# A change to a kernel

A Trainium2 kernel in raw Bass. Each change is traced through the code before it is run; then its result is given, and at the end why.

## The inputs

From the reference program:

~~~python
D_MODEL = 1024
BATCH = 1
SEQ = 512
DEPTH = 1
DEC_BATCH = 8
DEC_SEQ = 1
PAST_LEN = 2048
PAGE_SIZE = 128
HEAD_DIM = 64
MIX_WIDTH = D_MODEL
SGU_GROUPS = (MIX_WIDTH // 2) // HEAD_DIM
ATT_HEADS = (MIX_WIDTH // 2) // HEAD_DIM
SGU_WIDTH = SGU_GROUPS * HEAD_DIM
ATT_WIDTH = ATT_HEADS * HEAD_DIM
PROJ_COLS = 2 * SGU_WIDTH + 3 * ATT_WIDTH
CHUNK = 128
BLOCK = 128
DILATED_PATTERNS = ((128, 1), (512, 4), (2048, 16))
MAX_WINDOW = 2048
ROPE_THETA = 10000.0
N_EXPERT_GROUPS = 4
EXPERTS_PER_GROUP = 8
N_EXPERTS = N_EXPERT_GROUPS * EXPERTS_PER_GROUP
EXPERT_TOP_K = 2
D_EXPERT = 128
EPS = 1e-6
kernel_name = "hybrid_sgu_dilated_attn_hmoe_step"
_drawn_inputs = setup_inputs
def setup_inputs(seed: int = 0) -> dict:
    key = jax.random.key(seed)
    ks = jax.random.split(key, 20)
    f32 = jnp.float32
    nrm = lambda k, shape, scale: jax.random.normal(k, shape, f32) * scale
    buf = min(MAX_WINDOW, PAST_LEN)
    return {
        "x_prompt": nrm(ks[0], (BATCH, SEQ, D_MODEL), 1.0),
        "x_sample": nrm(ks[1], (DEC_BATCH, DEC_SEQ, D_MODEL), 1.0),
        "cache_win_k": nrm(ks[2], (DEPTH, DEC_BATCH, buf, ATT_HEADS, HEAD_DIM), 1.0),
        "cache_win_v": nrm(ks[3], (DEPTH, DEC_BATCH, buf, ATT_HEADS, HEAD_DIM), 1.0),
        "ln1_g": 1.0 + nrm(ks[4], (DEPTH, D_MODEL), 0.02),
        "w_in": nrm(ks[5], (DEPTH, D_MODEL, PROJ_COLS), D_MODEL ** -0.5),
        "sgu_norm_g": 1.0 + nrm(ks[6], (DEPTH, SGU_GROUPS, HEAD_DIM), 0.02),
        "sgu_w": nrm(ks[7], (DEPTH, SGU_GROUPS, CHUNK, CHUNK), CHUNK ** -0.5),
        "sgu_b": 1.0 + nrm(ks[8], (DEPTH, SGU_GROUPS, CHUNK), 0.02),
        "w_out": nrm(ks[9], (DEPTH, MIX_WIDTH, D_MODEL), MIX_WIDTH ** -0.5),
        "ln2_g": 1.0 + nrm(ks[10], (DEPTH, D_MODEL), 0.02),
        "w_router_group": nrm(ks[11], (DEPTH, D_MODEL, N_EXPERT_GROUPS), D_MODEL ** -0.5),
        "b_router_group": nrm(ks[12], (DEPTH, N_EXPERT_GROUPS), 0.01),
        "w_router_expert": nrm(ks[13], (DEPTH, D_MODEL, N_EXPERTS), D_MODEL ** -0.5),
        "b_router_expert": nrm(ks[14], (DEPTH, N_EXPERTS), 0.01),
        "w_gate": nrm(ks[15], (DEPTH, N_EXPERTS, D_MODEL, D_EXPERT), D_MODEL ** -0.5),
        "w_up": nrm(ks[16], (DEPTH, N_EXPERTS, D_MODEL, D_EXPERT), D_MODEL ** -0.5),
        "w_down": nrm(ks[17], (DEPTH, N_EXPERTS, D_EXPERT, D_MODEL), D_EXPERT ** -0.5),
        "lnf_g": 1.0 + nrm(ks[18], (D_MODEL,), 0.02),
    }
def setup_inputs(seed=0):
    import zlib
    import numpy as np
    out = dict(_drawn_inputs(seed))
    spreads = {}
    factors = {'sgu_norm_g': 2.786, 'ln2_g': 2.704, 'b_router_expert': 5.683, 'lnf_g': 2.908}
    for name, (base, spread) in spreads.items():
        noise = np.random.default_rng([zlib.crc32(name.encode()), seed]).standard_normal(out[name].shape)
        drawn = base * np.exp(spread * noise) if base else spread * noise
        out[name] = __import__('jax').numpy.asarray(drawn.astype(out[name].dtype))
    for name, factor in factors.items():
        out[name] = (out[name] * factor).astype(out[name].dtype)
    return out
~~~

## The kernel

This version passes the check below. Parts that the changes do not touch are left out, as marked.

~~~python
from contextlib import ExitStack
import numpy as np
import concourse.bass as bass
from concourse import mybir
F32 = mybir.dt.float32
I32 = mybir.dt.int32
F16 = mybir.dt.float16
ALU = mybir.AluOpType
ACT = mybir.ActivationFunctionType
AX = mybir.AxisListType.X
P = 128
D = 1024
KD = D // P
SEQ = 512
NS = 8
NT = SEQ // P + 1
HEADS, HD = 8, 64
W = HEADS * HD
PAST = 2048
DILATIONS = (1, 4, 16)
NPAT = len(DILATIONS)
# ... lines 22 to 46 left out
C_BIND = C_HM + HEADS
C_BINDT = C_BIND + NS
C_BIND4 = C_BINDT + NS * HEADS
# ... lines 50 to 52 left out
def constants():
# ... lines 54 to 81 left out
    bh = np.arange(NS * HEADS)
    for part in range(2):
        c[part * NS * HEADS + bh, C_HM + bh % HEADS] = 1
        c[part * NS * HEADS + bh, C_BIND + bh // HEADS] = 1
    c[bh // HEADS, C_BINDT + bh] = 1
    c[r, C_BIND4 + r // 64 * 4 + r % 32 // HEADS] = 1
# ... lines 88 to 91 left out
UNITS += [("mix", j) for j in range(4)]
# ... lines 93 to 97 left out
GROUP_AT = {"u": 0, "va": W, "q": 2 * W, "k": 3 * W, "v": 4 * W}
W_ORDER = ["q", "k", "va", "v", "u"]
def evacuated(n):
    scalar = UNITS[n][0] in BY_SCALAR
    return scalar, sum((u[0] in BY_SCALAR) == scalar for u in UNITS[:n + 1])
TURNS = [("h", 2 * t + c) for t in range(NT) for c in range(2)]
TURNS += [("q", t) for t in range(NT - 1)] + [("k", t) for t in range(NT - 1)]
TURNS += [("sgu", t) for t in range(NT)]
TURNS += [("h2", 2 * t + c) for t in range(NT) for c in range(2)]
TURN_BANK = [n % 2 for n in range(TURNS.index(("sgu", 0)))] + [1] * (NT - 1)
TURN_BANK += [n % 2 for n in range(len(TURNS) - len(TURN_BANK))]
TURN = {u: n for n, u in enumerate(TURNS)}
SPLIT = ("h", "sgu")
def turned_out(n):
    split = TURNS[n][0] in SPLIT
    return split, sum((u[0] in SPLIT) == split for u in TURNS[:n + 1])
LAST_ORDER = [NT - 1] + list(range(NT - 1))
TASKS = [(i, h) for i in range(4) for h in range(HEADS)]
TWOS = [(i, c) for i in range(4) for c in range(HEADS // 2)]
FILL = []
# ... lines 118 to 125 stand in the diff
    total, upto = sum(COST[kind] for kind, t, part in FILL), 0
    pieces = []
    for piece in FILL:
        if sum(ROOM[:n]) * total <= upto * sum(ROOM) < sum(ROOM[:n + 1]) * total:
            pieces.append(piece)
        upto += COST[piece[0]]
    return pieces
def finished_in(n):
    return [(kind, t) for kind, t, part in fill_of(n) if kind == "mix" or kind != "pv" and part == KD - 1]
SPLIT_AFTER = {at + i: (group, i) for group, at in ((4, 5), (5, 13)) for i in range(PIECES)}
TURN_AFTER = {28: ("sgu", 0), 29: ("sgu", 1), 30: ("sgu", 2), 31: ("sgu", 3)}
def build(nc, x_prompt, x_sample, cache_k, cache_v, ln1_g, w_in, sgu_g, sgu_wt, sgu_w, sgu_bt, sgu_b,
          w_out, ln2_g, w_router, b_router, w_gate, w_up, w_down, lnf_g, const,
          y_prompt, y_sample, k_prompt, v_prompt, k_sample, v_sample, sgu_v_sample):
    h2_dram = nc.dram_tensor("h2_rows", (ROWS, D), F32, kind="Internal").ap()
    q_dram = nc.dram_tensor("sample_q", (NS, W), F32, kind="Internal").ap()
    y2_dram = nc.dram_tensor("expert_rows", (2 * ROWS, D), F32, kind="Internal").ap()
    with ExitStack() as ctx:
# ... lines 144 to 148 left out
        hflat = sb("tokens_split", [P, KD * (SEQ + NS)])
        wflat = sb("weights_split", [P, 2 * KD * W])
        mid = sb("middle", [P, 4096 + 3072 + KD * P + 512])
# ... lines 152 to 159 left out
        sT = sb("sT", [P, NPAT, NS * HEADS])
        wr = sb("wr", [P, KD, NG + NE])
        gcol = sb("gcol", [P, KD])
# ... lines 163 to 168 left out
        def cut(base, at, *shape):
            n = int(np.prod(shape))
# ... lines 171 to 177 left out
        h2T, gv = cut(mid, 7168, KD, P), mid[:, 8192:8704]
# ... lines 179 to 184 left out
        hm2, bind2 = small[:, o:o + HEADS], small[:, o + HEADS:o + HEADS + NS]
        hm, bind = hm2[0:NS * HEADS], bind2[0:NS * HEADS]
        bindT = small[0:NS, o + HEADS + NS:o + HEADS + NS + NS * HEADS]
# ... lines 188 to 191 left out
        qn = cut(big, 4608, 2, W)
        qs = cut(big, 5632, W)
        kn = cut(big, 6144, NT, W)
        vn = cut(big, 8704, NT, W)
        kring = cut(big, 11264, 2, NPAT, W)
        prod = cut(big, 14336, NPAT, W)
        ptm = cut(big, 11264, NPAT, 2, 160)
        ptm_own = ptm.rearrange("p a g (b s) -> p a g b s", b=4)[:, :, :, :, 0:HEADS]
        masked = cut(big, 12800, W)
        diag = cut(big, 13312, NS * HEADS)[0:NS * HEADS]
        own = cut(big, 13376, NS * HEADS)[0:NS]
        attT = big[:, 15872:17920].bitcast(F16).rearrange("p (a c n) -> p a c n", a=2, c=4)
        sqt = cut(big, 17920, W)
        hbuf = cut(big, 15872, 2, D)
        vv = cut(big, 18432, NT, W)
        uu = cut(big, 20992, NT, W)
        cos = cut(big, 23552, NT, HD)
        sin = cut(big, 23552 + NT * HD, NT, HD)
        bcol = cut(big, 24192, HEADS)
        w00 = cut(big, 24200, HEADS)[0:NS]
        b0 = cut(big, 24208, HEADS)[0:NS]
        ew = big[:, :].rearrange("p (s m e n) -> p s m e n", s=4, m=3, e=2)
        hT = hflat[:, :].bitcast(F16).rearrange("p (a k n) -> p a k n", a=2, k=KD)
        wg = wflat[:, :].bitcast(F16).rearrange("p (s a k n) -> p s a k n", s=2, a=2, k=KD)
        pieces_a = [cut(vring, 1024 * i, 2, W) for i in range(3)] + [cut(mid, 7168, 2, W)]
        pieces_b = [cut(big, 4608 + 1024 * i, 2, W) for i in range(PIECES)]
# ... lines 218 to 224 left out
        xT = cut(hflat, 2048, 2, KD, P)
        sp_sb = cut(att, 0, 4, 512)
        pt_sb = cut(att, 2048, 2, 512)
        qb = cut(att, 3072, 2, 512)
        rtmp = cut(att, 0, W)
        vr = cut(vring, 0, 2, NPAT, W)
        h2n = cut(vring, 0, 2, D)
        x_sampleT = sT.rearrange("p a b -> p (a b)")[:, 0:KD * NS].rearrange("p (k b) -> p k b", k=KD)
        wt = h2T
        gvb = gv[:, 0:W]
        sall = gv[0:NS * HEADS, 0:NPAT * P + 1]
        at = [0]
        def route(*shape):
            n = int(np.prod(shape))
# ... lines 239 to 278 left out
        kq_in = [sem(f"keys_and_q_in{i}") for i in range(2)]
# ... lines 280 to 286 left out
        q_ready, k_ready = sem("q_ready"), sem("k_ready")
# ... lines 288 to 291 left out
        prods, sums = sem("prods"), sem("sums")
# ... lines 293 to 313 left out
        out_k, out_v, out_s, y_out = sem("out_k"), sem("out_v"), sem("out_s"), sem("y_out")
# ... lines 315 to 320 left out
        gate_v = [w[0].rearrange("e (p k) f -> p e (k f)", k=KD) for w in (w_gate, w_up)]
# ... lines 322 to 340 left out
        def _(sp):
            sp.dma_start(x[:, 0, :], xp[0]).then_inc(x_in[0], 16)
            sp.dma_start(x[:, 1, :], xp[1]).then_inc(x_in[1], 16)
            def load_w(n):
                if n == 4:
                    sp.wait_ge(self_s, 1)
                    sp.wait_ge(tp_ready, TURN[("k", NT - 2)] + 1)
                    sp.wait_ge(out_k, 32)
                elif n >= 1:
                    sp.wait_ge(w_split, PIECES * n)
                if n < 5:
                    at = GROUP_AT[W_ORDER[n]]
                    src = w_in_v[:, :, at:at + W]
                else:
                    src = w_out_v[:, :, (n - 5) * W:(n - 4) * W]
                for i, dst in enumerate(pieces(n)):
# ... lines 357 to 363 stand in the diff
            def load_q(b):
                sp.dma_start(qb[:, b % 2, :], q_dram[b].partition_broadcast(P)).then_inc(kq_in[b % 2], 16)
            def load_v(n):
                b, g = n // 2 + 4 * (n % 2), n % 2
                if n >= 2:
                    sp.wait_ge(sample_pv, n // 2)
                for p_, dil in enumerate(DILATIONS):
                    src = cache_v[0, b, PAST - P * dil:PAST:dil].rearrange("j h d -> j (h d)")
                    sp.dma_start(vr[:, g, p_, :], src).then_inc(v_in[g], 16)
            load_w(0)
            for t in range(2, NT - 1):
                sp.dma_start(x[:, t, :], xp[t]).then_inc(x_in[t], 16)
            sp.dma_start(x[0:NS, NT - 1, :], xs).then_inc(x_in[NT - 1], 16)
            sp.dma_start(cos[:, :, :], const[:, C_ROPE:C_ROPE + NT * HD].rearrange("p (t n) -> p t n", t=NT)).then_inc(rope_in, 16)
            sp.dma_start(sin[:, :, :], const[:, C_ROPE + NT * HD:C_LTRI].rearrange("p (t n) -> p t n", t=NT)).then_inc(rope_in, 16)
            load_k(0)
            load_w(1)
            load_k(1)
            sp.dma_start(gvb, sgu_g.partition_broadcast(P)).then_inc(gv_in, 16)
            sp.dma_start(mask, const[:, C_MASK:C_MASK + 4 * P]).then_inc(mask_in, 16)
            sp.dma_start(ltri[:, :], const[:, C_LTRI:C_LTRI + P]).then_inc(consts_in, 16)
            sp.dma_start(iota[:, :], const[:, C_IOTA:C_IOTA + TOTAL]).then_inc(consts_in, 16)
            sp.dma_start(small[:, :], const[:, C_M100:C_END]).then_inc(consts_in, 16)
            by_chunk = w_router.rearrange("p k n -> (p k) n").rearrange("(c p) n -> p c n", p=P)
            sp.dma_start(wr[:, :, :], by_chunk).then_inc(consts_in, 16)
            sp.dma_start(gcol[:, :], ln2_g.rearrange("(c p) -> p c", p=P), allow_slow_non_contiguous=True).then_inc(gcol_in, 16)
            sp.dma_start(rbias[:, :], b_router.partition_broadcast(P)).then_inc(consts_in, 16)
            sp.dma_start(bcol[:, :], sgu_bt).then_inc(consts_in, 16)
            sp.dma_start(w00[:, :], sgu_w.partition_broadcast(NS)).then_inc(consts_in, 16)
            sp.dma_start(b0[:, :], sgu_b.partition_broadcast(NS)).then_inc(consts_in, 16)
            load_w(2)
            sp.wait_ge(q_ready, NT)
            sp.dma_start(q_dram, qs[0:NS]).then_inc(q_stored, 16)
# ... lines 397 to 429 stand in the diff
            sp.wait_ge(out_k, 32)
            sp.wait_ge(out_s, 16)
            sp.wait_ge(fin_ready, 1)
            sp.wait_ge(h2w[0], 16)
            whole(1)
            sp.wait_ge(out_v, 32)
            sp.wait_ge(h2w[1], 16)
            whole(3)
            sp.wait_ge(acc_ready, UNIT[("out", 2 * NT - 1)] + 1)
            whole(2)
            whole(4)
            for t in range(NT):
                sp.wait_ge(h2w[t], 16)
            sp.wait_ge(r_done, NT)
            gate_up_load(sp, 5, 1)
            down_load(sp, 5)
# ... lines 446 to 463 left out
                    sp.wait_ge(y_landed[b], 8 * TOTAL)
            for b in range(2):
                sp.wait_ge(y_landed[b], 8 * PAIRS)
            rows = big[:, 0:2 * NT * D].rearrange("p (t k n) -> p t k n", t=NT, k=2)
            for t in LAST_ORDER:
                n = rows_of(t)
                for k in range(2):
                    at = k * ROWS + t * P
                    sp.dma_start(rows[0:n, t, k], y2_dram[at:at + n, :]).then_inc(rows_in[t], 16)
            for i, t in enumerate(LAST_ORDER):
                sp.wait_ge(y_ready, i + 1)
                sp.dma_start(yp[t] if t < NT - 1 else ys, x[0:rows_of(t), t, :]).then_inc(y_out, 16)
            sp.wait_ge(y_out, 16 * NT)
        @block.gpsimd
        def _(pool):
            nc.gpsimd.memset(epsc[:], EPS).then_inc(eps_set, 1)
# ... lines 480 to 497 stand in the diff
                                    pattern=[[0, HEADS], [1, P]], channel_multiplier=-1).then_inc(wt_mask, 1)
            pool.wait_ge(va_ready, NT)
            pool.dma_start(sgu_v_sample.rearrange("a b t h d -> (a b t) (h d)"), vn[0:NS, 4, :]).then_inc(out_s, 16)
            left(pool, ("v", NT - 1))
            pool.dma_start(vp, vv[:, 0:4, :]).then_inc(out_v, 16)
            pool.dma_start(v_sample.rearrange("a b t h d -> (a b t) (h d)"), vv[0:NS, 4, :]).then_inc(out_v, 16)
            for t in range(NT):
                pool.wait_ge(h2_ready, t + 1)
                pool.dma_start(h2_dram[t * P:t * P + rows_of(t), :], h2n[0:rows_of(t), t % 2, :]).then_inc(h2w[t], 16)
            pool.wait_ge(acc_ready, UNIT[("out", 2 * NT - 1)] + 1)
            nc.gpsimd.memset(xg[:, :, :], 0.0).then_inc(zeroed, 1)
            pool.wait_ge(zeroed, 1)
            for t in range(NT):
                pool.wait_ge(h2w[t], 16)
            pool.wait_ge(tab_ready, 1)
            def gather(n, b, first=False):
# ... lines 514 to 552 left out
            for s_, n_ in ((out_k, 32), (out_v, 32), (out_s, 16)):
                pool.wait_ge(s_, n_)
        @block.scalar
        def _(act):
# ... lines 557 to 610 left out
            def copy_unit(unit, dst):
                n = UNIT[unit]
                act.wait_ge(acc_ready, n + 1)
                nc.scalar.activation(dst, acc[n % 2][0:dst.shape[0], 0:W], ACT.Copy, scale=UNDO).then_inc(free_a, 1)
# ... lines 615 to 617 left out
            def va(t):
# ... lines 619 to 622 left out
                z = acc[n % 2][0:rows, 0:W]
# ... lines 624 to 647 left out
                                     scale=H_UP).then_inc(att_high, 1)
            def turn_head(kind, t):
                act.wait_ge(acc_ready, UNIT[("u", t)] + 1)
                turn_split((kind, t), hT[:, 0, 0:4, cols(t)])
            exps(0)
            exps(1)
            copy_unit(("v", 0), vv[:, 0, :])
            for n in range(len(TASKS)):
                if n > 0 and TASKS[n][1] == 0:
                    high_att(TASKS[n][0] - 1)
                copy_pt(n)
                if n + 2 < len(TASKS):
                    exps(n + 2)
                for kind, t in finished_in(n):
                    if kind != "mix":
                        copy_unit((kind, t), (vv if kind == "v" else uu)[0:rows_of(t), t, :])
                if n in SPLIT_AFTER:
# ... lines 665 to 671 stand in the diff
            high_att(NT - 2)
            act.wait_ge(fin_ready, 1)
            nc.scalar.activation(hT[:, 0, 4:8, cols(NT - 1)], fin.rearrange("p (c b) -> p c b", c=4),
                                 ACT.Copy, scale=H_UP).then_inc(fin_high, 1)
            turn_head("sgu", NT - 1)
            for i in range(PIECES):
                split_high(6, i)
            act.wait_ge(h_ready, NT)
            act.dma_start(gain[:, :], ln2_g.partition_broadcast(P)).then_inc(gain_in, 16)
            def square2(t, half):
                n, cols_ = rows_of(t), slice(half * 512, (half + 1) * 512)
                left(act, ("out", 2 * t + half))
                total = stat[0:n, 64 + t:65 + t] if half == 0 else stat[0:n, 16 + t:17 + t]
                nc.scalar.activation(sbk[half][0:n, :], x[0:n, t, cols_], ACT.Square, scale=D ** -0.5,
                                     accum_out=total).then_inc(sq2, 1)
            def root2(t):
                n, v = rows_of(t), stat[0:rows_of(t), 16 + t:17 + t]
# ... lines 689 to 691 left out
            def turn_x2(t, c):
# ... lines 693 to 697 left out
                else:
                    act.wait_ge(acc_ready, UNIT[("mix", 3)] + 1)
# ... lines 700 to 769 left out
        def _(dve):
# ... lines 771 to 799 left out
                                       in1=gain[0:n, :], op0=ALU.mult, op1=ALU.mult).then_inc(h_ready, 1)
            def rope(kind, t):
                u = UNIT[(kind, t)]
                n = rows_of(t)
                dst = kn[0:n, t] if kind == "k" else (qn[0:n, t % 2] if t < NT - 1 else qs[0:n])
                z = acc[u % 2][0:n, 0:W].rearrange("p (h n) -> p h n", h=HEADS)
                d3 = dst.rearrange("p (h n) -> p h n", h=HEADS)
                t3 = rtmp[0:n].rearrange("p (h n) -> p h n", h=HEADS)
                half = HD // 2
                def tb(table, a, b):
                    return table[0:n, t, a:b].unsqueeze(1).to_broadcast([n, HEADS, b - a])
                dve.wait_ge(acc_ready, u + 1)
                if kind == "q" and 2 <= t < NT - 1:
                    dve.wait_ge(tp_ready, TURN[("q", t - 2)] + 1)
                V.tensor_tensor(d3, z, tb(cos, 0, HD), ALU.mult)
                V.tensor_tensor(t3[:, :, 0:half], z[:, :, half:HD], tb(sin, 0, half), ALU.mult)
                V.tensor_tensor(t3[:, :, half:HD], z[:, :, 0:half], tb(sin, half, HD), ALU.mult).then_inc(free_d, 1)
# ... lines 817 to 826 stand in the diff
            split_low(0, 0)
            low_h(1)
            for i in range(1, PIECES):
                split_low(0, i)
            norm(2)
            norm(3)
            dve.wait_ge(rope_in, 32)
            rope("q", 0)
            low_h(2)
            norm(4)
            rope("q", 1)
            low_h(3)
            low_h(4)
            rope("q", 2)
            for i in range(PIECES):
                split_low(1, i)
            rope("q", 3)
            rope("q", 4)
            for t in range(NT):
                rope("k", t)
# ... lines 847 to 853 stand in the diff
            def add_mask(n):
                i, h = TASKS[n]
                width = P * (i + 1)
                dve.wait_ge(s_ready, n + 1)
                if n >= 4:
                    dve.wait_ge(p_turned, n - 3)
                V.tensor_tensor_reduce(out=sp_sb[:, n % 4, 0:width], in0=sbk[n % 2][:, 0:width],
                                       in1=mask[:, (3 - i) * P:4 * P], scale=-SCALE, scalar=3.0e38,
                                       op0=ALU.add, op1=ALU.min, accum_out=negm[:, n:n + 1]).then_inc(masked_s, 1)
            def scale_p(n):
                width = P * (TASKS[n][0] + 1)
                dve.wait_ge(exp_done, n + 1)
                step(V.reciprocal(den[:, n:n + 1], den[:, n:n + 1]))
                rows = sp_sb[:, n % 4, 0:width]
                V.tensor_scalar(rows, rows, den[:, n:n + 1], None, ALU.mult).then_inc(p_scaled, 1)
            def low_att(t):
# ... lines 870 to 873 left out
            def va(t):
                n = rows_of(t)
                dst = vn[0:n, t]
                g3 = dst.rearrange("p (h n) -> p h n", h=HEADS)
                r8, y8 = stat[0:n, 48:56], stat[0:n, 56:64]
                left(dve, ("va", t))
                V.tensor_reduce(r8, sqt[0:n].rearrange("p (h n) -> p h n", h=HEADS), AX, ALU.add).then_inc(va_sum, 1)
                dve.wait_ge(va_root, t + 1)
                step(V.reciprocal(y8, r8))
                step(V.tensor_tensor(g3, g3, y8.unsqueeze(2).to_broadcast([n, HEADS, HD]), ALU.mult))
                V.tensor_tensor(dst, dst, gvb[0:n], ALU.mult).then_inc(va_ready, 1)
            dve.wait_ge(mask_in, 16)
            dve.wait_ge(gv_in, 16)
            dve.wait_ge(self_s, 1)
            add_mask(0)
            add_mask(1)
            for t in range(NT):
# ... lines 891 to 898 stand in the diff
                return v.rearrange("p (h n) -> p h n", h=HEADS)
            R = NS * HEADS
            def sample_scores():
                dve.wait_ge(st_ready, 1)
                dve.wait_ge(va_ready, NT)
                step(V.tensor_scalar(sall[:, 0:NPAT * P], tp[0][0:R, 0:NPAT * P], SCALE, None, ALU.mult))
                step(V.tensor_tensor_reduce(out=stat[0:R, 40:48], in0=tp[0][0:R, 384:392], in1=hm, scale=SCALE,
                                            scalar=0.0, op0=ALU.mult, op1=ALU.add, accum_out=stat[0:R, 10:11]))
                step(V.tensor_scalar(sall[:, NPAT * P:], stat[0:R, 10:11], float(np.log(NPAT)), None, ALU.add))
                step(V.tensor_reduce(stat[0:R, 13:14], sall, AX, ALU.max))
                V.tensor_scalar(stat[0:R, 11:12], stat[0:R, 13:14], -1.0, None, ALU.mult).then_inc(sall_ready, 1)
            def sample_probs():
# ... lines 911 to 917 stand in the diff
                dve.wait_ge(ptm_zeroed, 1)
                src = tp[1][:, 0:NPAT * R].rearrange("p (a g b h) -> p a g b h", a=NPAT, g=2, b=4)
                for g in range(2):
                    V.tensor_copy(ptm_own[:, :, g], src[:, :, g])
                V.tensor_copy(own, tp[1][0:NS, NPAT * R:(NPAT + 1) * R]).then_inc(ptm_ready, 1)
            def mix(j):
                u = UNIT[("mix", j)]
                dve.wait_ge(acc_ready, u + 1)
                for g in range(2):
                    cols_ = slice((2 * j + g) * HD, (2 * j + g + 1) * HD)
                    src = acc[u % 2][:, g * 256:(g + 1) * 256].rearrange("p (t n) -> p t n", t=4)
                    last = V.scalar_tensor_tensor(out=uu[:, 0:4, cols_], in0=src,
                                                  scalar=bcol[:, 2 * j + g:2 * j + g + 1], in1=uu[:, 0:4, cols_],
                                                  op0=ALU.add, op1=ALU.mult)
                last.then_inc(free_d, 1)
            def low_head(kind, t):
# ... lines 934 to 936 left out
            add_mask(2)
            scale_p(0)
            scale_p(1)
            for n in range(len(TASKS)):
                if n > 0 and TASKS[n][1] == 0:
                    low_att(TASKS[n][0] - 1)
                if n + 3 < len(TASKS):
                    add_mask(n + 3)
                for kind, t in finished_in(n):
                    if kind == "mix":
                        if t == 0:
                            left(dve, ("u", NT - 2))
                        mix(t)
                if n + 2 < len(TASKS):
                    scale_p(n + 2)
                if n in SPLIT_AFTER:
# ... lines 953 to 961 stand in the diff
                    dve.wait_ge(gcol_in, 16)
# ... lines 963 to 971 stand in the diff
                    step(V.tensor_tensor(h8(tmp8), h8(tmp8), g8(b0[:, :]), ALU.add))
            left(dve, ("u", NT - 1))
            V.tensor_tensor(us, us, tmp8, ALU.mult).then_inc(sgu_s_ready, 1)
            dve.wait_ge(sample_pv, 4)
            V.tensor_tensor(h8(masked), h8(tp[0][:, :]), g8(hm2), ALU.mult).then_inc(heads_masked, 1)
            low_att(NT - 2)
            dve.wait_ge(fin_high, 1)
            V.scalar_tensor_tensor(out=hT[:, 1, 4:8, cols(NT - 1)], in0=fin.rearrange("p (c b) -> p c b", c=4),
                                   scalar=H_UP, in1=hT[:, 0, 4:8, cols(NT - 1)],
                                   op0=ALU.mult, op1=ALU.subtract).then_inc(fin_copied, 1)
            low_head("sgu", NT - 1)
            for i in range(PIECES):
                split_low(6, i)
            def add_out(t, half):
                n, u = rows_of(t), UNIT[("out", 2 * t + half)]
                dve.wait_ge(acc_ready, u + 1)
                xh = x[0:n, t, half * 512:(half + 1) * 512]
                V.scalar_tensor_tensor(out=xh, in0=acc[u % 2][0:n, :], scalar=UNDO, in1=xh,
                                       op0=ALU.mult, op1=ALU.add).then_inc(free_d, 1)
            def times(t, half):
# ... lines 992 to 996 left out
                V.tensor_tensor(h2n[0:n, t % 2, :].rearrange("p (k q) -> p k q", k=KD)[:, :, q],
                                x[0:n, t, :].rearrange("p (q k) -> p k q", k=KD)[:, :, q],
                                gain[0:n, :].rearrange("p (q k) -> p k q", k=KD)[:, :, q], ALU.mult).then_inc(times_gain, 1)
# ... lines 1000 to 1003 left out
            def logits(t):
# ... lines 1005 to 1007 left out
                V.scalar_tensor_tensor(out=L[0:n, t, :], in0=(ptb, ovb)[t % 2][0:n, 0:36],
                                       scalar=stat[0:n, 16 + t:17 + t], in1=rbias[0:n, :],
                                       op0=ALU.mult, op1=ALU.add).then_inc(logits_done, 1)
            def first_half(t):
                v = stat[0:rows_of(t), 64 + t:65 + t]
                dve.wait_ge(sq2, 2 * t + 1)
                V.tensor_scalar(v, v, EPS, None, ALU.add).then_inc(half_ms, 1)
# ... lines 1015 to 1041 left out
            def over_t(v, m):
                return v.unsqueeze(2).to_broadcast([P, v.shape[1], m])
            def over_r(v, t=NT):
                return v.unsqueeze(1).to_broadcast([P, t, v.shape[1]])
            L4 = L[:, :, 0:NG]
            step(V.tensor_reduce(gmax, L4, AX, ALU.max))
# ... lines 1048 to 1050 left out
            step(V.tensor_reduce(gidx, gpick, AX, ALU.min))
            step(V.tensor_tensor(gpick, over_r(m100[:, 0:NG]), over_t(gidx, NG), ALU.is_equal))
            og = gpick.unsqueeze(3).to_broadcast([P, NT, NG, EPG])
# ... lines 1054 to 1056 left out
            step(V.tensor_reduce(sel, lmul.rearrange("p t (g e) -> p t e g", g=NG), AX, ALU.add))
            for k, s_ in enumerate((sel, sel2)):
                ok = o12[:, k * NT:(k + 1) * NT, :]
                step(V.tensor_reduce(m12[:, k, :], s_, AX, ALU.max))
                step(V.tensor_tensor(pickt, s_, over_t(m12[:, k, :], EPG), ALU.is_ge))
                step(V.tensor_tensor(pickt, pickt, over_r(m100), ALU.mult))
                step(V.tensor_reduce(i12[:, k, :], pickt, AX, ALU.min))
                step(V.tensor_tensor(ok, over_r(m100), over_t(i12[:, k, :], EPG), ALU.is_equal))
                if k == 0:
                    step(V.scalar_tensor_tensor(out=sel2, in0=ok, scalar=NEG, in1=sel, op0=ALU.mult, op1=ALU.add))
            V.tensor_tensor(ex, m12[:, 1, :], m12[:, 0, :], ALU.subtract).then_inc(eexp_in, 1)
            for k in range(2):
                rows_ = slice(k * NT, (k + 1) * NT)
                ins = V.tensor_tensor(
                    O[:, rows_].rearrange("p t (g e) -> p t g e", g=NG), og,
                    o12[:, rows_, :].unsqueeze(2).to_broadcast([P, NT, NG, EPG]), ALU.mult)
# ... lines 1073 to 1075 left out
            V.tensor_reduce(par, by_pair[:, :, :, 1], AX, ALU.add)
            step(V.tensor_tensor(pair_hot, by_pair[:, :, :, 0], by_pair[:, :, :, 1], ALU.add))
            V.tensor_tensor(val_q[0], pair_hot.unsqueeze(2).to_broadcast([P, 2 * NT, 2, PAIRS]),
                            val[:, :, :].unsqueeze(3).to_broadcast([P, 2 * NT, 2, PAIRS]), ALU.mult)
# ... lines 1080 to 1085 left out
            step(V.tensor_reduce(rk, OX, AX, ALU.add))
            V.tensor_scalar(r2, rk, float(CAP), 1000.0, ALU.is_ge, ALU.mult)
            step(V.scalar_tensor_tensor(out=r1, in0=par, scalar=float(CAP), in1=rk, op0=ALU.mult, op1=ALU.add))
            step(V.tensor_tensor(r1, r1, r2, ALU.add))
# ... lines 1090 to 1094 left out
            def table(part, a, b, bank):
                m = b - a
                dve.wait_ge(tabs, part + 1)
                src = bank[:, 0:2 * m].rearrange("p (v n) -> p v n", v=2)
                dst = tab.rearrange("p (v n) -> p v n", v=2)[:, :, a:b]
                V.tensor_scalar(dst, src, FAR, None, ALU.add).then_inc(tab_ready, 1)
            def more_tables():
# ... lines 1102 to 1105 left out
                V.scalar_tensor_tensor(out=slot_no, in0=par, scalar=float(CAP), in1=lo, op0=ALU.mult, op1=ALU.add)
                step(V.scalar_tensor_tensor(out=r4, in0=hi, scalar=float(PAIRS), in1=pair_no, op0=ALU.mult, op1=ALU.add), dv_more)
# ... lines 1108 to 1113 left out
                for v in range(2):
                    ins = V.tensor_tensor(vq[:, :, v, :], vq[:, :, v, :],
                                          val[:, :, v:v + 1].to_broadcast([P, 2 * NT, m]), ALU.mult)
# ... lines 1117 to 1120 left out
            V.tensor_reduce(pair_no, pair_hot, AX, ALU.add)
            dve.wait_ge(gexp, 1)
            step(V.tensor_reduce(gsum, ge, AX, ALU.add))
            dve.wait_ge(eexp, 1)
            step(V.tensor_scalar(gp, ex, 1.0, None, ALU.add))
# ... lines 1126 to 1129 left out
            step(V.tensor_reduce(r2[:, 0:1], acc[1][:, 256:256 + NE], AX, ALU.max))
# ... lines 1131 to 1161 left out
            def add_rows(t):
# ... lines 1163 to 1165 left out
                step(V.scalar_tensor_tensor(out=xt, in0=rows[0:n, t, 0], scalar=gates[0:n, 0, t:t + 1], in1=xt,
                                            op0=ALU.mult, op1=ALU.add))
                V.scalar_tensor_tensor(out=xt, in0=rows[0:n, t, 1], scalar=gates[0:n, 1, t:t + 1], in1=xt,
                                       op0=ALU.mult, op1=ALU.add).then_inc(mixed, 1)
# ... lines 1170 to 1183 left out
        def _(pe):
# ... lines 1185 to 1202 left out
            def project(unit):
# ... lines 1204 to 1206 left out
                for k in range(KD):
# ... lines 1208 to 1210 left out
            def three_passes(out, tokens, k, place, columns, rows=None):
                for high_low, part in ((0, 0), (0, 1), (1, 0)):
                    ins = T.matmul(out, (hT if rows is None else rows)[:, high_low, k if rows is None else k - 4, tokens],
                                   wg[:, place, part, k, columns],
                                   start=k == 0 and high_low + part == 0, stop=k == KD - 1 and high_low == 1)
                return ins
            def part_of(unit, k):
                kind, t = unit
                u, n = UNIT[unit], rows_of(t)
                ins = three_passes(acc[u % 2][0:n, 0:W], slice(t * P, t * P + n), k, W_ORDER.index(kind) % 2, slice(0, W))
                if k == KD - 1:
                    ins.then_inc(acc_ready, 1)
            def turn_qk(kind, t):
                pe.wait_ge(q_ready if kind == "q" else k_ready, t + 1)
                turns((kind, t), quarter(qn[:, t % 2] if kind == "q" else kn[:, t]))
# ... lines 1226 to 1251 left out
                    pe.wait_ge(pt_copied, n)
                for j in range(TASKS[n][0] + 1):
                    ins = T.transpose(ptb[:, j * P:(j + 1) * P], sp_sb[:, n % 4, j * P:(j + 1) * P], ident[:, :])
                ins.then_inc(p_turned, 1)
            def pv(c):
                i, chunk = TWOS[c]
                pe.wait_ge(pt_copied, 2 * c + 2)
                if chunk == 0:
                    left(pe, ("v", i))
                    if i >= 1:
                        pe.wait_ge(att_low, i)
                for j in range(i + 1):
                    for odd in range(2):
                        h = 2 * chunk + odd
                        ins = T.matmul(ovb[64 * odd:64 * odd + 64, chunk * P:(chunk + 1) * P],
                                       vv[:, j, h * HD:(h + 1) * HD], pt_sb[:, odd, j * P:(j + 1) * P],
                                       start=j == 0, stop=j == i)
# ... lines 1269 to 1275 stand in the diff
                    T.transpose(tp[0][0:R, p_ * P:(p_ + 1) * P], sT[:, p_, :], ident[:, :])
                T.matmul(tp[0][0:R, 384:392], bindT, stat[0:NS, 32:40], start=True, stop=True).then_inc(st_ready, 1)
            def turn_probs():
                pe.wait_ge(sp_ready, 1)
                for p_ in range(NPAT):
                    T.transpose(tp[1][:, p_ * R:(p_ + 1) * R], sall[:, p_ * P:(p_ + 1) * P], ident[0:R, 0:R])
                T.matmul(tp[1][0:NS, NPAT * R:(NPAT + 1) * R], bind, diag, start=True, stop=True).then_inc(stb_ready, 1)
            def sample_values(n):
                for g in range(2):
                    pe.wait_ge(v_in[g], 48 * (n + 1))
                if n == 0:
                    pe.wait_ge(ptm_ready, 1)
                    left(pe, ("v", NT - 1))
                for p_ in range(NPAT):
                    for g in range(2):
                        rows = 32 * (2 * g + (n + p_) % 2)
                        ins = T.matmul(tp[0][rows:rows + 32, :], ptm[:, p_, g, 32 * n:32 * n + 32], vr[:, g, p_, :],
                                       start=n == 0 and p_ < 2, stop=n == 3 and p_ > 0)
# ... lines 1294 to 1298 left out
            def mix(j):
                u = UNIT[("mix", j)]
# ... lines 1301 to 1308 left out
            def fill(kind, t, part):
                if kind == "pv":
                    sample_values(t)
                    return
                if kind == "mix":
                    mix(t)
                    return
                if part == 0:
                    free_wait(pe, UNIT[(kind, t)])
                    pe.wait_ge(w_split, PIECES * (W_ORDER.index(kind) + 1))
                part_of((kind, t), part)
            def turn_head(kind, t):
                left(pe, ("mix", 3))
                turns((kind, t), quarter(uu[:, t]))
            scores(0)
            for t in range(NT):
                project(("va", t))
                if t == 0:
                    scores(1)
            project(("v", 0))
            for n in range(len(TASKS)):
                turn_p(n)
                if n % 2 == 1 and n + 3 < len(TASKS):
                    scores((n + 3) // 2)
                for piece in fill_of(n):
                    fill(*piece)
                if n % 2 == 1:
# ... lines 1336 to 1344 stand in the diff
                src = h2T if t < NT - 1 else x_sampleT
                wait_turned_out(pe, ("h2", 2 * t + half))
                if t == 0:
                    pe.wait_ge(fin_copied, 1)
                elif t == 1:
                    pe.wait_ge(att_low, NT - 1)
                else:
                    pe.wait_ge(logits_done, t - 1)
                for k in range(4 * half, 4 * half + 4):
                    ins = T.matmul((ptb, ovb)[t % 2][0:n, 0:36], src[:, k, 0:n], wr[:, k, :],
                                   start=k == 0, stop=k == KD - 1)
                if half == 1:
                    ins.then_inc(r_done, 1)
            def x_turns(t, half):
                left(pe, ("out", 2 * t + half))
                turns(("h2", 2 * t + half), quarter(x[0:rows_of(t), t, :], half * 512))
            def project_out(t, half):
# ... lines 1362 to 1370 left out
                for k in range(KD):
# ... lines 1372 to 1416 left out
            for t in range(NT - 1):
                later = NT - 1 - t
                for k in range(2):
                    ins = T.matmul(acc[0][:, (t + 1) * NE:NT * NE], ones[:, :],
                                   picked[k][:, t:t + 1, :].to_broadcast([P, later, NE]), start=False,
                                   stop=t == NT - 2 and k == 1)
            ins.then_inc(ranks, 1)
            def table_sums(part, a, b):
                m = b - a
                pe.wait_ge(onehots, part + 1)
                for kt in range(2 * NT):
                    n = rows_of(kt % NT)
                    ins = T.matmul(tp[part][:, 0:2 * m], onehot_p[0:n, kt, :], val_q[part][0:n, kt, :, :],
# ... lines 1430 to 1436 left out
            def turn_x(n, b):
                pe.wait_ge(x_landed[b], gathered(n, b))
                for k in range(KD):
                    ins = T.transpose(sbk[k // 4][:, (k % 4) * P:(k % 4 + 1) * P], xg[:, b, k * P:(k + 1) * P], ident[:, :])
                ins.then_inc(turned, 1)
            def gate_up(base, j):
# ... lines 1443 to 1446 left out
                for k in range(KD):
                    for e in range(2):
                        ins = T.matmul((ptb, ovb)[b][e * CAP:(e + 1) * CAP, 0:2 * FE], xT[:, b, k, e * CAP:(e + 1) * CAP],
                                       places[slot][:, 0:2, e, k * FE:(k + 1) * FE], start=k == 0, stop=k == KD - 1)
# ... lines 1451 to 1495 left out
def kernel(**inputs):
# ... lines 1497 to 1500 left out
    feeds = {
# ... lines 1502 to 1508 left out
        "w_router": np.concatenate([a["w_router_group"][0], a["w_router_expert"][0]], 1).reshape(P, KD, NG + NE),
# ... lines 1510 to 1513 left out
    outs = [("y_prompt", (1, SEQ, D)), ("y_sample", (NS, 1, D)),
            ("k_prompt", (1, 1, SEQ, HEADS, HD)), ("v_prompt", (1, 1, SEQ, HEADS, HD)),
            ("k_sample", (1, NS, 1, HEADS, HD)), ("v_sample", (1, NS, 1, HEADS, HD)),
            ("sgu_v_sample", (1, NS, 1, HEADS, HD))]
# ... lines 1518 to 1528 left out
~~~

## The check

Each version is built for the chip and then run in the instruction-level simulator with its race detector on. The run must end, and the outputs must be finite and agree with the reference within bounds. A version can fail by a data race, a semaphore race, a deadlock, NaN or inf, wrong values, a read of memory that it has not written, or a refusal by the build. The simulator fills memory that was never written with NaN and refuses most reads of bytes that still belong to an earlier tile.

## Change 1, to the kernel above

~~~diff
--- before.py
+++ after.py
@@ -118,8 +118,10 @@
 for _t in range(1, NT):
     FILL += [("v", _t, part) for part in range(KD)]
 for _t in range(4):
-    FILL += [("u", _t, part) for part in range(KD)] + [("pv", _t, 0)]
-FILL += [("mix", j, 0) for j in range(4)] + [("u", NT - 1, part) for part in range(KD)]
+    FILL += [("u", _t, part) for part in range(KD)]
+FILL += [("mix", 0, 0), ("mix", 1, 0), ("pv", 0, 0), ("mix", 2, 0), ("mix", 3, 0), ("pv", 1, 0)]
+FILL += [("u", NT - 1, part) for part in range(4)] + [("pv", 2, 0)] + [("u", NT - 1, part) for part in range(4, KD)]
+FILL += [("pv", 3, 0)]
 COST = {"v": 7, "u": 7, "mix": 11, "pv": 20}
 ROOM = [32 - 4 * (i + 1) for i, h in TASKS]
 def fill_of(n):
@@ -357,7 +359,7 @@
                     sp.dma_start(dst, src[:, 2 * i:2 * i + 2, :]).then_inc(w_loaded[n // 4][i], 16)
             def load_k(b):
                 if b >= 2:
-                    sp.wait_ge(prods, b - 1)
+                    sp.wait_ge(prods, NPAT * (b - 1))
                 for p_, dil in enumerate(DILATIONS):
                     src = cache_k[0, b, PAST - P * dil:PAST:dil].rearrange("j h d -> j (h d)")
                     sp.dma_start(kring[:, b % 2, p_, :], src).then_inc(kq_in[b % 2], 16)
@@ -397,33 +399,35 @@
             sp.wait_ge(q_stored, 16)
             load_q(0)
             load_q(1)
-            for b in range(2, NS):
-                if b == 4:
+            for b in range(2, 6):
+                if b == 3:
                     load_w(3)
+                if b == 5:
+                    load_w(4)
                 load_k(b)
                 load_q(b)
-            load_w(4)
             sp.wait_ge(w_split, 4 * PIECES)
             sp.dma_start(wt[:, :, :], sgu_wt).then_inc(wt_in, 16)
             load_v(0)
             load_v(1)
+            for b in range(6, NS):
+                load_k(b)
+                load_q(b)
             load_w(5)
-            for b in range(2, 6):
-                load_v(b)
             load_w(6)
-            for b in range(6, NS):
+            for b in range(2, NS):
                 load_v(b)
             sp.wait_ge(masked_s, len(TASKS))
             sp.wait_ge(s_ready, len(TASKS))
             sp.wait_ge(self_s, 1)
-            sp.wait_ge(prods, NS)
+            sp.wait_ge(prods, NPAT * NS)
             sp.wait_ge(w_split, 7 * PIECES)
             def whole(j):
                 gate_up_load(sp, j, 0)
                 gate_up_load(sp, j, 1)
                 down_load(sp, j)
             whole(0)
-            sp.wait_ge(sums, NS)
+            sp.wait_ge(sums, NPAT * NS)
             sp.wait_ge(acc_ready, UNIT[("mix", 3)] + 1)
             sp.wait_ge(sgu_s_ready, 1)
             sp.wait_ge(tp_ready, TURN[("sgu", NT - 1)] + 1)
@@ -480,18 +484,10 @@
             nc.gpsimd.memset(ones[:], 1.0).then_inc(ones_set, 1)
             kp = k_prompt.rearrange("a b (t p) h d -> (a b p) t (h d)", p=P)
             vp = v_prompt.rearrange("a b (t p) h d -> (a b p) t (h d)", p=P)
-            for b in range(NS):
-                if b == 3:
-                    pool.wait_ge(k_ready, NT)
-                    pool.dma_start(kp, kn[:, 0:4, :]).then_inc(out_k, 16)
-                    pool.dma_start(k_sample.rearrange("a b t h d -> (a b t) (h d)"), kn[0:NS, 4, :]).then_inc(out_k, 16)
-                pool.wait_ge(kq_in[b % 2], 64 * (b // 2 + 1))
-                if b >= 1:
-                    pool.wait_ge(sums, b)
-                nc.gpsimd.tensor_tensor(
-                    prod[:, :, :], kring[:, b % 2],
-                    qb[:, b % 2, :].unsqueeze(1).to_broadcast([P, NPAT, W]), ALU.mult).then_inc(prods, 1)
-            pool.wait_ge(prods, NS)
+            pool.wait_ge(k_ready, NT)
+            pool.dma_start(kp, kn[:, 0:4, :]).then_inc(out_k, 16)
+            pool.dma_start(k_sample.rearrange("a b t h d -> (a b t) (h d)"), kn[0:NS, 4, :]).then_inc(out_k, 16)
+            pool.wait_ge(prods, NPAT * NS)
             nc.gpsimd.memset(ptm[:, :, :, :], 0.0).then_inc(ptm_zeroed, 1)
             pool.wait_ge(wt_in, 16)
             nc.gpsimd.affine_select(out=wt[:, :, :], in_=wt[:, :, :], compare_op=ALU.is_ge, fill=0.0, base=0,
@@ -665,7 +661,7 @@
                     split_high(*SPLIT_AFTER[n])
                 if n in TURN_AFTER:
                     turn_head(*TURN_AFTER[n])
-                if n == 5:
+                if n == 17:
                     act.wait_ge(sall_ready, 1)
                     nc.scalar.activation(sall, sall, ACT.Exp, bias=stat[0:64, 11:12],
                                          accum_out=stat[0:64, 12:13]).then_inc(sexp, 1)
@@ -817,10 +813,16 @@
                 dve.wait_ge(free_d, evacuated(u)[1])
                 V.tensor_tensor(dst, dst, rtmp[0:n], ALU.add).then_inc(q_ready if kind == "q" else k_ready, 1)
                 dve.wait_ge(q_ready if kind == "q" else k_ready, t + 1)
-            def sum_prod(b):
-                dve.wait_ge(prods, b + 1)
-                V.tensor_reduce(sT[:, :, b * HEADS:(b + 1) * HEADS],
-                                prod[:, :, :].rearrange("p a (h n) -> p a h n", h=HEADS), AX, ALU.add).then_inc(sums, 1)
+            def key_scores(n):
+                b, p_ = divmod(n, NPAT)
+                if p_ == 0:
+                    dve.wait_ge(kq_in[b % 2], 64 * (b // 2 + 1))
+                if n >= NPAT:
+                    dve.wait_ge(sums, n - NPAT + 1)
+                V.tensor_tensor(prod[:, p_], kring[:, b % 2, p_], qb[:, b % 2, :], ALU.mult).then_inc(prods, 1)
+                dve.wait_ge(prods, n + 1)
+                V.tensor_reduce(sT[:, p_, b * HEADS:(b + 1) * HEADS],
+                                prod[:, p_].rearrange("p (h n) -> p h n", h=HEADS), AX, ALU.add).then_inc(sums, 1)
             norm(0)
             norm(1)
             low_h(0)
@@ -847,7 +849,7 @@
                 if t < PIECES:
                     split_low(2, t)
                 if t >= 2:
-                    sum_prod(t - 2)
+                    key_scores(t - 2)
             pr = rtmp[0:NS]
             step(V.tensor_tensor(pr, qs[0:NS], kn[0:NS, 4], ALU.mult))
             V.tensor_reduce(stat[0:NS, 32:40], pr.rearrange("p (h n) -> p h n", h=HEADS), AX, ALU.add).then_inc(self_s, 1)
@@ -891,8 +893,7 @@
                 va(t)
                 if t < PIECES:
                     split_low(3, t)
-                if t in (0, 1, 3):
-                    sum_prod(3 + t - t // 3)
+                key_scores(3 + t)
             def g8(v):
                 return v.unsqueeze(2).to_broadcast([v.shape[0], HEADS, HD])
             def h8(v):
@@ -911,7 +912,7 @@
                 dve.wait_ge(sexp, 1)
                 step(V.reciprocal(stat[0:R, 14:15], stat[0:R, 12:13]))
                 step(V.tensor_scalar(sall, sall, stat[0:R, 14:15], None, ALU.mult))
-                dve.wait_ge(prods, NS)
+                dve.wait_ge(prods, NPAT * NS)
                 V.tensor_scalar(diag, ident[0:R, 0:R], sall[:, NPAT * P:], None, ALU.mult).then_inc(sp_ready, 1)
             def sample_columns():
                 dve.wait_ge(stb_ready, 1)
@@ -953,9 +954,9 @@
                     split_low(*SPLIT_AFTER[n])
                 if n in TURN_AFTER:
                     low_head(*TURN_AFTER[n])
-                if n in (1, 3):
-                    sum_prod(NS - 2 + n // 2)
-                if n == 5:
+                if n < 16:
+                    key_scores(8 + n)
+                if n == 17:
                     dve.wait_ge(consts_in, 128)
                     V.tensor_copy(before_h, ltri[:, :])
                     V.tensor_copy(iota_h, iota[:, 0:P])
@@ -963,9 +964,9 @@
                     V.tensor_tensor(wr[:, :, :], wr[:, :, :], gcol[:, :].unsqueeze(2).to_broadcast([P, KD, NG + NE]),
                                     ALU.mult).then_inc(wr_scaled, 1)
                     sample_scores()
-                if n == 7:
+                if n == 19:
                     sample_probs()
-                if n == 9:
+                if n == 21:
                     sample_columns()
                 if n == 10:
                     step(V.tensor_tensor(h8(tmp8), h8(vs_), g8(w00[:, :]), ALU.mult))
@@ -1269,7 +1270,7 @@
                 ins.then_inc(pv_done, 1)
             R = NS * HEADS
             def turn_scores():
-                pe.wait_ge(sums, NS)
+                pe.wait_ge(sums, NPAT * NS)
                 pe.wait_ge(self_s, 1)
                 pe.wait_ge(consts_in, 128)
                 for p_ in range(NPAT):
@@ -1336,9 +1337,9 @@
                     pv(n // 2)
                 if n in TURN_AFTER:
                     turn_head(*TURN_AFTER[n])
-                if n == 5:
+                if n == 17:
                     turn_scores()
-                if n == 8:
+                if n == 20:
                     turn_probs()
             def router(t, half):
                 n = rows_of(t)
~~~

### Trace

1. Hunks in order.
 (a) FILL: the "pv" pieces (sample_values on PE) move behind mix 0/1, mix 2/3, u4 part 3 and the end.
 (b) load_k: wait becomes `prods >= NPAT*(b-1)`.
 (c) SP order: load_w(3) at b == 3, load_w(4) at b == 5, k/q 6 and 7 after wt and v0/v1; load_w(5), load_w(6), then load_v(2..7).
 (d) Pool loses the products and keeps k_ready, the out_k DMAs, the prods wait and the ptm memset.
 (e) Softmax and sample steps move from n = 5, 7, 9 to 17, 19, 21 on ACT, DVE and PE (PE 5→17, 8→20).
 (f) DVE gets `key_scores(n)`, 24 pieces: 0..2 in the k rope loop (t = 2, 3, 4), 3..7 in the va loop, 8..23 at tasks 0..15.

2. Count of key_scores. `key_scores(t - 2)` for t = 2..4 gives 0, 1, 2. `key_scores(3 + t)` for t = 0..4 gives 3..7. `if n < 16: key_scores(8 + n)` gives 8..23. In total 24 = NPAT*NS, in order, so `prods` and `sums` both end at 24.

3. key_scores semaphores. For n = 0: b = 0, waits kq_in[0] ≥ 64, which is three key DMAs plus one q DMA. For b = 2 the wait is 128, for b = 6 256. Can increments of b+2 satisfy the wait for b early? load_k(b+2) waits prods ≥ 3(b+1), so key DMAs of b+2 are issued after batch b's products, which follow the wait. load_q(b+2) is behind load_k(b+2) on SP. For b = 0 and 1, load_k(0) and load_k(1) precede load_q(0) and load_q(1) with no mixing on one semaphore. load_k(2) waits prods ≥ 3, which is batch 0 done. Exact totals therefore hold.

4. prod and sT hazards. prod[:, p_] is rewritten at n only after `sums >= n - 2`, i.e. piece n-3 reduced. That is the same p_. The reduce waits `prods >= n + 1`, covering the product's write. sT column blocks are distinct. kring slot b%2 is reloaded after prods covers all three pieces of b; qb likewise, since load_q follows load_k. Closed.

5. Engine rules: tensor_tensor on DVE with fp32 SBUF inputs from partition 0, `[P, W]` each, same quadrant. The reduce takes `[P, 8, 64]` to `[P, 8]`. Legal.

6. Does prod or qb alias anything live? prod at big 14336..15872; ptm at 11264 lies over kring (11264..14336); masked 12800, diag 13312, own 13376 lie in kring too. Pool's memset waits prods ≥ 24, so kring is dead. ptm is 3*2*160 = 960 words, 11264..12224. diag is written after DVE's prods wait of 24; both sit inside kring. qb at att 3072..4096, sp_sb at 0..2048, pt_sb 2048..3072, rtmp 0..512. No overlap. attT and sqt start at 15872. Closed.

7. pieces of weights against kring: pieces_b are big 4608 + 1024*i for i < PIECES, with KD/2 = 4 suggested by `2 * i:2 * i + 2`: 4608..8704, i.e. qn, qs and kn. pieces_a are vring 0..3072 and mid 7168..8192. So vr and wt share storage with pieces_a, as v ring and h2T. Which n uses which set is in the omitted `pieces`; `w_loaded[n // 4]` and the printed waits for n == 4 (kn, qn turns, out_k) suggest n ≥ 4 uses pieces_b and n < 4 pieces_a. Then load_v(0) and wt need w_split 4*PIECES, printed immediately before. load_w(5) waits w_split 20 and load_w(6) 24.

8. SP progress, with deadlock in view. load_k(2) needs prods 3: DVE pieces 0..2 need kq_in[0] from load_k(0), load_q(0). load_q(0) follows q_ready NT and q_stored; DVE rope q comes before rope k. Fine. Then load_q(2).
 b == 3: load_w(3) waits w_split ≥ 3*PIECES = 12; split 2 occurs in the k rope loop at t < 4. Its ACT partner is in the omitted ACT lines. DVE pieces at t = 4 and before do not need load_w(3). load_k(3) needs prods 6: pieces 3..5 at va t = 0..2 of b = 1. In the va loop `split_low(3, t)` at t = 0 precedes `key_scores(3)`; it needs load_w(3), issued on SP after load_k(2)/load_q(2), whose wait is prods 3 only. Good: prods 3 is produced in the rope loop. load_w(3) does not wait prods 6.
 Pieces 6, 7 at va t = 3, 4 need b = 2, loaded before load_w(3). Good.
 load_k(3) and load_q(3): prods 6 arrives at va t = 2. load_k(4): prods 9, i.e. pieces 6, 7 in va and 8 at task 0.

9. b == 5: load_w(4) comes after load_k(4)/load_q(4), so after prods 9, and waits self_s, tp_ready for k turns, out_k 32. out_k is issued on Pool after k_ready NT. No dependence on prods now. Then load_k(5) needs prods 12: pieces 9..11 (b = 3) at tasks 1..3. SPLIT_AFTER starts group 4 at n = 5; load_w(4) was issued after task 0's piece 8. At task 5 DVE runs split_low(4, 0), then key_scores(13), b = 4, loaded. Good.
 After load_k(5) SP waits w_split ≥ 16. Group 3 is split in the va loop. wt into h2T overlies pieces_a[3], split then. load_v(0), load_v(1) have no sample_pv wait. load_k(6) needs prods 15 (pieces 12..14, b = 4, tasks 4..6); those need load_k(4) and load_q(4). load_k(7) needs prods 18 (b = 5, tasks 7..9), loaded before. Piece 18 at task 10 needs b = 6: issued after prods 15. Piece 21 at task 13 needs b = 7, after prods 18 at task 9.
 load_w(5) waits w_split 20: group 4 splits at tasks 5..8. It is issued after load_k(7), about task 9; needed at n = 13. pieces_b[0..3] free then. load_w(6) waits w_split 24, tasks 13..16. Used after the tasks.

10. load_v(2) now stands behind load_w(6), and waits sample_pv ≥ 1, which is sample_values(0) on PE. sample_values(0) needs v_in[g] ≥ 48 from load_v(0), load_v(1). Good. sample_values(1) needs v 2 and 3, issued after load_w(6) at about task 16. PE fill position: sample_values(0) must come after ptm_ready, produced at DVE n = 21, which needs PE turn_probs at n = 20.

11. Where does pv 0 fall? Costs: v 4*8*7 = 224; u 0..3 4*8*7 = 224; mix 44; u4 56; pv 80; total 628. ROOM: 28 for 8 tasks, 24, 20, 16; sum 704. Cumulative ROOM after n tasks: n = 8 224, 16 416, 24 576, 28 640.
 pv 0 starts at upto 224 + 224 + 22 = 470; 470*704/628 = 526.9. 416 + 20k: n = 21 begins at 516, ends 536. So pv 0 falls in fill_of(21).
 The `fill_of(n)` pieces run on PE at task 21, before the `n == 20`/`n == 17` block of that same trip but after trip 20's turn_probs. PE at trip 21: turn_p(21), scores(12), fill → sample_values(0) waits ptm_ready. DVE sample_columns runs at DVE trip 21 after add_mask(24), finished_in(21) mix, scale_p(23). Possible cycle.

12. DVE trip 21: add_mask(24) waits s_ready ≥ 25 and p_turned ≥ 21. scores(12) covers tasks 24 and 25 and is issued on PE at n = 21, as `(n + 3) // 2` = 12, before fill. Good. p_turned 21 is turn_p(20). scale_p(23) waits exp_done ≥ 24, from ACT exps(23), at ACT n = 21: `copy_pt(21)` then exps(23). copy_pt(21) waits p_turned 22, turn_p(21) on PE, before fill. exps(23) needs masked_s 24, add_mask(23) at DVE trip 20. Good.
 DVE finished_in(21): mixes in fill_of(21)? mix 0 at 448*1.121 = 502.2: ROOM slot 20 is 496..516, so n = 20. mix 1 at 459 → 514.6, n = 20. pv 0 at 470, n = 21. mix 2 at 490 → 549.3: n = 22 (536..556). mix 3 at 501 → 561.6: n = 23. pv 1 at 512 → 574.0, n = 23. So at 21 no mix. DVE trip 20: mix(0), mix(1) wait acc_ready; PE issues them in trip 20's fill before turn_probs. DVE mix(0) also waits `left(dve, ("u", NT-2))`, u3's evacuation on ACT. u3 parts end at 448, before 502: its last part starts 441 → 494.4, slot 19 (476..496). ACT copies it in trip 19. Good.

13. PE mix in trip 20 against tp, sp order: mix bodies are partly left out; acc bank free waits go by UNIT order, ("mix", j) between u3 and u4 as UNITS shows mix appended. u4 after mixes in FILL keeps the unit order. PE needs of mix 0 may include wt_mask: Pool's affine_select after wt_in, after prods 24 (task 15). Well before trip 20.

14. tp banks: turn_scores at PE 17 writes tp[0], turn_probs tp[1] at 20; sample_values accumulates into tp[0] at 21.. TURN_AFTER starts at 28 with TURN_BANK 1 for the sgu turns, so tp[1] only.
 sample_values(3): pv 3 at upto 608 → 681.6: slots 28..31 begin at 640 with 16... ROOM check: tasks 24..31 have ROOM 16, cumulative 576 + 128 = 704; 681.6 is n = 30 (672..688). pv 2 at 512 + 20 + 28 = 560 → 627.8, n = 27 (624..640). turn tp[0] use later ("sgu", 4) comes after, and `sample_pv ≥ 4` gates masked.

15. sT/stat flow: ACT Exp at ACT 17 waits sall_ready; DVE sample_scores at DVE 17 waits st_ready from PE 17 (end of trip). PE trip 17 end needs sums 24, DVE trip 15. Does PE trip 17 need DVE trip 18 work? turn_p(17) needs p_scaled 18: scale_p(17) at DVE 15. scores(10) at 17 needs sbk free through masked_s of 18, 19: add_mask(19) at DVE 16. Fine. DVE 17 waits on PE 17: fill there, the first parts of u3, its bank freed by ACT's copy of u1 in trip 14, before ACT's sall wait. ACT's u copies stand before the Exp in program order within a trip. finished_in includes u, but no unit finishes in trip 17: u2 finishes in trip 16 and u3 in trip 19. Good.
 DVE 19 sample_probs waits sexp from ACT 17. Then PE 20 waits sp_ready. Good. DVE 21 waits stb_ready PE 20: fine.

16. n == 10 block: DVE uses vs_, w00, tmp8 and `consts_in` no longer waited before it. The wait `dve.wait_ge(consts_in, 128)` moved from n = 5 to n = 17, while `if n == 10:` stays. w00, b0 and bcol are loaded with consts_in increments. What orders the n == 10 reads of w00 and b0? On DVE, earlier waits: kq_in, mask_in, gv_in, rope_in, self_s, w_split partners. The w00 DMA is on SP before load_w(2) and q_dram; but issue order is not completion. The DMA page says later completion on the same queue says nothing about an earlier DMA with other k: w00 into 8 partitions runs on k ≤ 8 engines, and descriptors of one engine complete under strongly ordered semaphore writes. Knowing kq_in does not carry a sync on consts_in.

17. Could another wait cover it? The n == 10 block opens directly with `step(V.tensor_tensor(h8(tmp8), h8(vs_), g8(w00[:, :]), ALU.mult))`; the printed `b0` add follows. DVE's earlier left-out lines are 771-799 (norm, splits), 870-873, 934-936; none of the printed lines waits consts_in earlier. Through another engine: ACT or PE waits on consts_in before DVE 10? PE's `consts_in` wait is in turn_scores, now at 17; formerly 5. Pool's printed lines have no consts wait. ident must be loaded by another route, left out. A transitive order is thus not printed.

18. Consequence: w00 read on DVE at n == 10 against a DMA write with no wait. With the race detector on, this is an unordered pair even if data landed long ago. The values would be right in time. bcol in mix is at n ≥ 20, after the wait. wr, iota, ltri stay behind the wait.

19. Weighing. Counts, loads, rings and the pv order close. The fault met first is the read of w00 and b0 at task 10 before the `consts_in` wait now standing at task 17. It holds on every schedule unless a left-out line orders it. The forecast is a data race report.

Verdict before the run: it fails with a data race (chance of passing: 14 in 100).

### Result

The version passed the check.

## Why change 1 passed

A near version deadlocked:

~~~text
DeadlockException: Deadlock detected!
simulate(): machine quiescent with 5 timeline(s) still parked — deadlock:
  Core 0: PE waits for DVE, DVE waits for PE.
  The program has branches, so an instruction said to be still to come may never run.
  Core 0: PE is stuck at I-4038 (EventSemaphore, just before kernel.py:1293): ptm_ready (Sem163) is 0 and must be >= 1. DVE I-2479 (TensorCopy, kernel.py:923) would add 1, but comes 25 instructions after I-2444, where DVE is stuck.
[cut]
~~~

From that version to this one:

~~~diff
--- before.py
+++ after.py
@@ -118,9 +118,9 @@
 for _t in range(1, NT):
     FILL += [("v", _t, part) for part in range(KD)]
-for _t in range(3):
+for _t in range(4):
     FILL += [("u", _t, part) for part in range(KD)]
-FILL += [("u", 3, part) for part in range(4)] + [("pv", 0, 0)] + [("u", 3, part) for part in range(4, KD)]
-FILL += [("mix", 0, 0), ("pv", 1, 0), ("mix", 1, 0), ("mix", 2, 0), ("pv", 2, 0), ("mix", 3, 0)]
-FILL += [("u", NT - 1, part) for part in range(4)] + [("pv", 3, 0)] + [("u", NT - 1, part) for part in range(4, KD)]
+FILL += [("mix", 0, 0), ("mix", 1, 0), ("pv", 0, 0), ("mix", 2, 0), ("mix", 3, 0), ("pv", 1, 0)]
+FILL += [("u", NT - 1, part) for part in range(4)] + [("pv", 2, 0)] + [("u", NT - 1, part) for part in range(4, KD)]
+FILL += [("pv", 3, 0)]
 COST = {"v": 7, "u": 7, "mix": 11, "pv": 20}
 ROOM = [32 - 4 * (i + 1) for i, h in TASKS]
~~~

The place where the near version broke is the spot where PE takes ("pv", 0). `sample_values(0)` has `pe.wait_ge(ptm_ready, 1)`; `ptm_ready` comes from DVE's `sample_columns` at n == 21, which waits for `stb_ready` from `turn_probs` at PE n == 20. Within a PE trip, `fill(*piece)` runs before `turn_probs`, so the piece must fall in trip 21 or later.

The line that ensures it is `FILL += [("mix", 0, 0), ("mix", 1, 0), ("pv", 0, 0), ...`. Cost before the piece is 224 + 224 + 22 = 470 of 628; scaled by ROOM's 704 this is 526.9, inside trip 21 (516 to 536).

The near version put the piece after part 3 of u3: 224 + 168 + 28 = 420, scaled 470.8, trip 18 (456 to 476). PE then waits for `ptm_ready` before issuing the turn that leads to it. The message agrees: `ptm_ready` is 0, and DVE is stuck 25 instructions before the TensorCopy that would raise it. The part shown does not name DVE's own wait; likely one on work PE issues after that point.

The rule comes from the code: a wait must not stand ahead of the same engine's instruction that leads to its increment.

On a chip. No chip run of this version is shown, and a pass in the simulator leaves that open.

The trace in hindsight. Step 16 went wrong: "Knowing kq_in does not carry a sync on consts_in." It took the DMA page's warning about a later DMA on fewer engines and applied it backwards. `w00` and `b0` go to 8 partitions, so at most 8 engines. `load_q(0)`, issued later on the same SP queue, spans 128 partitions and uses 16. The page says each engine's semaphore increment lands after all its earlier writes. `key_scores(0)` waits for `kq_in[0]` at 64, the exact total of three key DMAs and that q DMA, so `w00` and `b0` have landed before n == 10. Which of these rules the race detector models is not shown; it reported nothing.

In the kernel before the change, the `consts_in` wait at n == 5 protected those reads. The conclusions of steps 17 to 19 about `w00` and `b0` rest on step 16 and fall with it; the forecast fault is not in this version. Steps 11 and 12 recount correctly and close the real risk. Step 6 misplaces `sqt`: it is cut at 17920, and of the two only `attT` starts at 15872; its conclusion that `prod` ends before both still holds.

To carry over. When a cost table places waiting work in an engine's stream, compute the trip and check it follows the same engine's instruction that leads to the awaited increment. When a semaphore wait moves later, check whether the full count of a later DMA on the same queue, covering all the earlier one's engines, already orders the reads.
